# A change to a kernel

A Trainium2 kernel in Tile. Each change is traced through the code before it is run; then its result is given, and at the end why.

## The inputs

From the reference program:

~~~python
D_MODEL = 1024
BATCH = 1
SEQ = 2048
DEPTH = 1
GLA_HEADS = 4
GLA_DK = 64
GLA_DV = 128
GLA_GATE_RANK = 16
GLA_GATE_TAU = 16.0
GLA_CHUNK = 64
GLA_QK = GLA_HEADS * GLA_DK
GLA_V = GLA_HEADS * GLA_DV
ATTN_HEADS = 8
ATTN_HEAD_DIM = 64
ATTN_DIM = ATTN_HEADS * ATTN_HEAD_DIM
DILATED_PAIRS = ((128, 1), (512, 4), (2048, 16))
ATTN_BLOCK = 128
MIX_WIDTH = GLA_V + ATTN_DIM
IN_SPLITS = (GLA_QK, GLA_QK, GLA_V, GLA_V, GLA_GATE_RANK, ATTN_DIM, ATTN_DIM, ATTN_DIM)
IN_WIDTH = sum(IN_SPLITS)
D_FF = 2816
CONV_WIDTH = 3
N_MOD = 6
EPS = 1e-6
kernel_name = "hybrid_gla_dilated_attn_convffn_block"
_drawn_inputs = setup_inputs
def setup_inputs(seed: int = 0) -> dict:
    key = jax.random.key(seed)
    ks = jax.random.split(key, 17)
    f32 = jnp.float32
    L = DEPTH
    def nrm(k, shape, scale):
        return jax.random.normal(k, shape, f32) * scale
    return {
        "x": nrm(ks[0], (BATCH, SEQ, D_MODEL), 1.0),
        "c": nrm(ks[1], (BATCH, D_MODEL), 1.0),
        "w_ada": nrm(ks[2], (L, D_MODEL, N_MOD * D_MODEL), 0.5 * D_MODEL ** -0.5),
        "b_ada": nrm(ks[3], (L, N_MOD * D_MODEL), 0.02),
        "norm1_g": 1.0 + nrm(ks[4], (L, D_MODEL), 0.02),
        "w_in": nrm(ks[5], (L, D_MODEL, IN_WIDTH), D_MODEL ** -0.5),
        "gla_w_gate": nrm(ks[6], (L, GLA_GATE_RANK, GLA_QK), GLA_GATE_RANK ** -0.5),
        "gla_b_gate": nrm(ks[7], (L, GLA_QK), 0.02),
        "gla_norm_g": 1.0 + nrm(ks[8], (L, GLA_DV), 0.02),
        "q_norm_g": 1.0 + nrm(ks[9], (L, ATTN_HEAD_DIM), 0.02),
        "k_norm_g": 1.0 + nrm(ks[10], (L, ATTN_HEAD_DIM), 0.02),
        "w_out": nrm(ks[11], (L, MIX_WIDTH, D_MODEL), MIX_WIDTH ** -0.5),
        "norm2_g": 1.0 + nrm(ks[12], (L, D_MODEL), 0.02),
        "w_up": nrm(ks[13], (L, D_MODEL, 2 * D_FF), D_MODEL ** -0.5),
        "conv_w": nrm(ks[14], (L, CONV_WIDTH, 2 * D_FF), CONV_WIDTH ** -0.5),
        "conv_b": nrm(ks[15], (L, 2 * D_FF), 0.02),
        "w_down": nrm(ks[16], (L, D_FF, D_MODEL), D_FF ** -0.5),
    }
def setup_inputs(seed=0):
    import zlib
    import numpy as np
    out = dict(_drawn_inputs(seed))
    spreads = {}
    factors = {'norm1_g': 8.0,
     'gla_b_gate': 8.0,
     'gla_norm_g': 8.0,
     'q_norm_g': 8.0,
     'k_norm_g': 8.0,
     'norm2_g': 8.0,
     'conv_b': 8.0}
    for name, (base, spread) in spreads.items():
        noise = np.random.default_rng([zlib.crc32(name.encode()), seed]).standard_normal(out[name].shape)
        drawn = base * np.exp(spread * noise) if base else spread * noise
        out[name] = __import__('jax').numpy.asarray(drawn.astype(out[name].dtype))
    for name, factor in factors.items():
        out[name] = (out[name] * factor).astype(out[name].dtype)
    return out
~~~

## The kernel

This version passes the check below. Parts that the changes do not touch are left out, as marked.

~~~python
import math
from contextlib import ExitStack
import numpy as np
import concourse.bass as bass
import concourse.tile as tile
from concourse import mybir
from concourse.masks import make_identity
F32 = mybir.dt.float32
F32R = mybir.dt.float32r
U32 = mybir.dt.uint32
AF = mybir.ActivationFunctionType
ALU = mybir.AluOpType
AX = mybir.AxisListType
PSUM = bass.MemoryType.PSUM
DRAM = bass.MemoryType.DRAM
P = 128
T = 512
NCH = 4
KD = 8
NF = 22
EPS = 1e-6
BIG = 1e30
GATE = 6
FIRST = (0, 1, 2, 3)
LEAD = 1
ORDER0 = "g0 g1 g2 g3 V0 q0 q1 W0 q2 q3 V1 q4 q5 q6 q7 W1".split()
ORDER = "W0 V0 q0 q1 q2 g0 q3 V1 q4 g1 q5 q6 g2 q7 g3 W1".split()
CONST_COLS = {}
TC = dict(schedule_with_timeline_sim=True)
# ... lines 30 to 33 left out
    def win(t, d):
        far = np.where(half == 0, -P, 64)[:, None] + np.arange(64)[None, :]
        mid = np.broadcast_to(np.arange(-64, 64)[None, :], (P, P))
        rel = t[:, None] - np.concatenate([far, mid, far], 1)
        b = np.where((rel >= 0) & (rel <= P), -float(d) * rel, -BIG)
        return np.concatenate([b, np.where(half[:, None] == 0, -BIG, b[:, 0:64])], 1)
# ... lines 40 to 64 left out
def mask_table():
    p = np.arange(P) % 32
    q = np.arange(32)
    ms = []
    for s in (16, 8, 4, 2, 1):
        same = p[:, None] // (2 * s) == q[None, :] // (2 * s)
        ms.append(same & (p[:, None] % (2 * s) < s) & (q[None, :] % (2 * s) >= s))
    return np.ascontiguousarray(np.concatenate(ms, 1).astype(np.uint32))
def scale_table():
    h = 2 * np.arange(4)[None, :] + np.arange(P)[:, None] // 64
    return 0.125 * 2.0 ** (h + 1.0)
def sum_table():
    p = np.arange(P)
    blk = (p[:, None] // 64 == p[None, :] // 64) / 64.0
    tri = (p[:, None] <= p[None, :]) / 16.0
    return np.ascontiguousarray(np.concatenate([blk, tri], 1).astype(np.float32))
CONSTS = const_table()
SUMS = sum_table()
MASKS = mask_table()
TABS = (KD, KD, 48, 1, 1, 132, 44, 4)
def beside(a, na, b, nb):
    acc = 0.0
    done = object()
    for _ in b:
        acc += na / nb
        while acc >= 1.0:
            acc -= 1.0
            if next(a, done) is done:
                acc = -1e9
    for _ in a:
        pass
def along(a, na, b, nb):
    acc = 0.0
    done = object()
    for _ in b:
        acc += na / nb
        while acc >= 1.0:
            acc -= 1.0
            if next(a, done) is done:
                acc = -1e9
        yield
    for _ in a:
        pass
def chain(*gs):
    for g in gs:
        yield from g
class K:
    def __init__(self, tc, A, ctx):
        self.tc, self.nc, self.A, self.ctx = tc, tc.nc, A, ctx
        pool = lambda name, bufs, **kw: ctx.enter_context(tc.tile_pool(name=name, bufs=bufs, **kw))
# ... lines 115 to 123 left out
        self.at = pool("at", 1)
# ... lines 125 to 130 left out
    def cload(self, name, shape, dt=F32):
        t = self.const.tile(list(shape), dt, name=name + "_sb")
        self.loads.append(self.nc.sync.dma_start(t, self.A[name]))
        return t
    def C(self, name):
        o, n = CONST_COLS[name]
        return self.ct[:, o:o + n]
    def pa(self, name="psa"):
        return self.psa.tile([P, T], F32, name="psa")
    def pg(self):
        return self.psg.tile([P, T], F32, name="psg")
    @property
    def dq(self):
        return self.nc.gpsimd if self.planned else self.nc.sync
    def copy(self, out, in_):
        self.evac += 1
        if self.evac % 2:
            self.nc.scalar.copy(out, in_)
        else:
            self.nc.vector.tensor_copy(out, in_)
    def consts(self):
        nc, A = self.nc, self.A
        self.ct = self.const.tile(list(CONSTS.shape), F32, name="consts_sb")
# ... lines 154 to 156 left out
        self.halo = self.const.tile([P, 44, 2], F32, name="halo")
        raw = self.at.tile([P, T], F32, name="graw", tag="pt", bufs=5)
        self.gw = self.const.tile([96, 256], F32R, name="gw")
# ... lines 160 to 169 left out
        self.blk = self.const.tile([P, P], F32R, name="blk")
        self.tri = self.const.tile([P, P], F32R, name="tri")
        sums = self.at.tile([P, T], F32, name="sums", tag="pt", bufs=5)
# ... lines 173 to 175 left out
        self.st = self.const.tile([P, 4, P], F32, name="state")
        nc.vector.memset(self.st, 0.0)
        self.sb = []
        for i in range(2):
            t = self.const.tile([P, 4, P], F32, name=f"sbd{i}")
            nc.vector.memset(t, 0.0)
            self.sb.append(t)
    def scratch(self):
        d = lambda n, s: self.dr.tile(list(s), F32, name=n)
        self.D = []
        for c in range(NCH):
            self.D.append(dict(
                gq=d(f"gq{c}", [2, P, T]), gk=d(f"gk{c}", [2, P, T]), gv=d(f"gv{c}", [T, T]), rg=d(f"rg{c}", [T, T]),
                la=d(f"la{c}", [T, 256]),
                q=d(f"q{c}", [4, P, T]), qn=d(f"qn{c}", [4, P, T]), k=d(f"k{c}", [4, P, T]), kn=d(f"kn{c}", [4, P, T]), k4=d(f"k4{c}", [4, P, T]), v=d(f"v{c}", [4, T, P]),
                y=d(f"y{c}", [8, P, T]), x1=d(f"x1{c}", [8, P, T])))
    def wslot(self, src, n=1024):
        nc = self.nc
        raw = self.wraw.tile([P, 1088], F32, name="wraw")
        ld = self.dq.dma_start(raw[:, :n], src)
        if self.held:
            self.tie(ld, self.held.pop())
        hi = self.whi.tile([P, 1088], F32R, name="whi")
        lo = self.wlo.tile([P, 1088], F32R, name="wlo")
        nc.scalar.copy(hi[:, :n], raw[:, :n])
        nc.vector.tensor_tensor(lo[:, :n], raw[:, :n], hi[:, :n].bitcast(F32), op=ALU.subtract)
        return hi, lo
    def wblock(self, src, k, m):
        hi, lo = self.wslot(src, k * m)
        vh = hi[:, :k * m].rearrange("p (k m) -> p k m", k=k)
        vl = lo[:, :k * m].rearrange("p (k m) -> p k m", k=k)
        return [(vh[:, i], vl[:, i]) for i in range(k)]
# ... lines 208 to 221 left out
        def down(g):
            n = min(4, NF - 4 * g)
            yield from (("w_down", (4 * g + q,), n, 1024 // n) for q in range(n))
        def ffn(c):
            for g in range(6):
                for f in range(4 * g, min(4 * g + 4, NF)):
                    yield from (("w_up", (f + NF * half,), KD, P) for half in range(2))
                if g:
                    yield from down(g - 1)
            if c == NCH - 1:
                yield from down(5)
# ... lines 233 to 241 left out
    def weights(self, name, *idx, ahead=3):
        while len(self.wready) <= self.wpos + ahead and self.wleft:
            n, i, k, m = self.wleft.pop(0)
            self.wready.append(((n, i), self.wblock(self.A[n][i], k, m)))
        key, w = self.wready[self.wpos]
        assert key == (name, idx), (key, name, idx)
        self.wready[self.wpos] = None
        self.wpos += 1
        return w
    def mm3(self, ps, ws, hs, first=True, shared=False):
        nc = self.nc
        n = len(ws)
        for k in range(n):
            (wh, wl), (hh, hl) = ws[k], hs[k]
            nc.tensor.matmul(ps, wh, hh, start=first and k == 0, stop=False, skip_group_check=shared)
            nc.tensor.matmul(ps, wh, hl, start=False, stop=False, skip_group_check=shared)
            self.lastmm = nc.tensor.matmul(ps, wl, hh, start=False, stop=k == n - 1, skip_group_check=shared)
        self.hist.append((n, self.lastmm))
    def ada_setup(self):
        nc, c = self.nc, self.A["c"]
        self.cond = self.const.tile([P, 1024], F32, name="cond")
# ... lines 263 to 267 left out
        self.qgs = self.const.tile([P, 4], F32, name="qgs")
        self.kgs = self.const.tile([P, 1], F32, name="kgs")
        self.ones = self.const.tile([P, P], F32R, name="ones")
        nc.vector.memset(self.ones.bitcast(F32), 1.0 / 1024)
        self.eps = self.const.tile([P, 1], F32, name="eps")
        nc.vector.memset(self.eps, EPS)
        th = self.at.tile([P, 1024], F32, name="th", tag="v4", bufs=1)
        tanh = nc.scalar.activation(th, self.cond, AF.Tanh, scale=0.5)
        pre = nc.scalar.preload_act_table_set("natural_log_exp_and_others")
        self.tc.add_manual_dep(pre.ins, tanh.ins.name, mybir.DependencyInfo(mybir.DependencyClass.Sync, mybir.DependencyReason.DATA))
# ... lines 278 to 280 left out
        self.mod = self.const.tile([P, 48], F32, name="mod")
        self.G1 = self.const.tile([P, KD], F32, name="G1")
        self.G2 = self.const.tile([P, KD], F32, name="G2")
    def tie(self, inst, to):
        self.tc.add_manual_dep(inst.ins, to.ins.name, mybir.DependencyInfo(mybir.DependencyClass.Sync, mybir.DependencyReason.DATA))
    def after(self, inst):
        self.tc.add_manual_dep(inst.ins, self.gate_ins.ins.name, mybir.DependencyInfo(mybir.DependencyClass.Sync, mybir.DependencyReason.DATA))
    def soon(self, inst, n=20):
        for m, mm in reversed(self.hist):
            n -= m
            if n < 0:
                break
        self.tc.add_manual_dep(inst.ins, mm.ins.name, mybir.DependencyInfo(mybir.DependencyClass.Sync, mybir.DependencyReason.DATA))
    def ada_load(self, b, raws, q=None):
        n = 1024 // len(raws)
        for i, raw in enumerate(raws):
            (q or self.nc.sync).dma_start(raw, self.A["w_ada"][b][:, i * n:(i + 1) * n])
        return b, raws
    def ada(self, b, raws):
        n = 1024 // len(raws)
        m = self.mod[:, b:b + 1]
        for i, raw in enumerate(raws):
            self.last = self.nc.vector.tensor_tensor_reduce(raw, raw, self.cond[:, i * n:(i + 1) * n], 0.5, m if i else self.ba[:, b:b + 1], ALU.mult, ALU.add, m)
        self.ada_end(b)
    def ada_end(self, b):
        nc = self.nc
        m = self.mod[:, b:b + 1]
        for j, G, g in ((1, self.G1, self.n1), (4, self.G2, self.n2)):
            if b // KD == j:
                k = b % KD
                nc.vector.scalar_tensor_tensor(G[:, k:k + 1], m, 1.0, g[:, k:k + 1], op0=ALU.add, op1=ALU.mult)
    def ada_late(self):
# ... lines 313 to 316 left out
        for n in range(len(parts) + 2):
            if n < len(parts):
                b, j = parts[n]
                raw = self.gp.tile([P, T], F32, name="wada", tag=("ghi", "glo")[j])
# ... lines 321 to 324 left out
            if n >= 2:
# ... lines 326 to 328 left out
                self.tc.add_manual_dep(t.ins, self.lastmm.ins.name, mybir.DependencyInfo(mybir.DependencyClass.Sync, mybir.DependencyReason.DATA))
# ... lines 330 to 332 left out
    def load_x(self, c):
        xs = []
        for k in range(KD):
            t = self.xp.tile([P, T], F32, name="x")
            self.dq.dma_start(t, self.A["xT"][c, k])
            xs.append(t)
        return xs
    def newton(self, y, v, n):
        nc = self.nc
        t = self.gp.tile([P, T], F32, name="nwt", tag="ghi")[:, :n]
        nc.vector.scalar_tensor_tensor(t, v, self.eps[:, 0:1], y, op0=ALU.add, op1=ALU.mult)
        nc.vector.tensor_tensor(t, t, y, op=ALU.mult)
        nc.vector.scalar_tensor_tensor(y, t, -3.0, y, op0=ALU.add, op1=ALU.mult)
    def norm_stats(self, src, step=False):
        acc = None
        for k in range(KD):
            acc = self.square(acc, src(k))
        return self.norm_end(acc, step)
    def square(self, acc, x, sq=None):
        nc = self.nc
        if sq is None:
            sq = self.tmp.tile([P, T], F32, name="sq", bufs=3)
        nc.scalar.activation(sq, x, AF.Square)
        if acc is None:
            acc = self.tmp.tile([P, T], F32, name="rstd", bufs=2)
            nc.vector.tensor_copy(acc, sq)
        else:
            nc.vector.tensor_tensor(acc, acc, sq, op=ALU.add)
        return acc
    def norm_end(self, acc, step=False, split=False, more=()):
        nc = self.nc
        ms = self.pa()
        if split:
            hi, lo = (self.tmp.tile([P, T], F32R, name="sq", bufs=3) for _ in range(2))
# ... lines 367 to 373 left out
        rstd = self.tmp.tile([P, T], F32, name="rstd", bufs=2)
        nc.scalar.activation(rstd, ms, AF.Ln, bias=self.eps)
        nc.scalar.activation(rstd, rstd, AF.Exp, scale=-0.5)
        if step:
            t = self.tmp.tile([P, T], F32, name="sq", bufs=3)
# ... lines 379 to 382 left out
        return rstd
    def norm_mod(self, src, rstd, G, sh, keep=False):
        return [self.norm_mod1(src(k), k, rstd, G, sh, keep) for k in range(KD)]
    def norm_mod1(self, x, k, rstd, G, sh, keep=False):
        nc = self.nc
        t = self.tmp.tile([P, T], F32, name="sq", bufs=3) if keep else x
        nc.vector.scalar_tensor_tensor(t, x, G[:, k:k + 1], rstd, op0=ALU.mult, op1=ALU.mult)
        hi = self.hp.tile([P, T], F32R, name="hhi")
        nc.scalar.activation(hi, t, AF.Identity, bias=sh[:, k:k + 1])
        lo = self.hp.tile([P, T], F32R, name="hlo")
        nc.vector.scalar_tensor_tensor(lo, t, sh[:, k:k + 1], hi.bitcast(F32), op0=ALU.add, op1=ALU.subtract)
        return hi, lo
    def norm_mod0(self, x, k, rstd, G, sh):
        nc = self.nc
        nc.vector.scalar_tensor_tensor(x, x, G[:, k:k + 1], rstd, op0=ALU.mult, op1=ALU.mult)
        hi = self.hp.tile([P, T], F32R, name="hhi")
        nc.scalar.activation(x, x, AF.Identity, bias=sh[:, k:k + 1])
        nc.scalar.copy(hi, x)
        lo = self.hp.tile([P, T], F32R, name="hlo")
        nc.vector.tensor_tensor(lo, x, hi.bitcast(F32), op=ALU.subtract)
        return hi, lo
    def proj(self, c, hs, hook=None, done=()):
        nc, A, D = self.nc, self.A, self.D[c]
        put_off = c == NCH - 1
        def stage(tag=None):
            if tag:
                return self.up.tile([P, T], F32, name="stg", tag=tag)
            return self.xp.tile([P, T], F32, name="stg", tag="x")
        def chan(b):
            w = self.weights("w_ch", b)
            ps = self.pg()
            self.mm3(ps, w, hs)
            return ps
        def qk(b):
            ps = done[4 + b] if 4 + b in done else chan(4 + b)
            sq = self.gp.tile([P, T], F32, name="sq", tag="ghi")
            nc.scalar.activation(sq, ps, AF.Square)
            sh, sl = (self.gp.tile([P, T], F32R, name="sqr", tag="glo") for _ in range(2))
# ... lines 421 to 433 left out
            o4 = self.up.tile([P, T], F32, name="o4", tag="y0")
# ... lines 435 to 438 left out
            else:
                nc.vector.tensor_copy(o4.rearrange("p (r m) -> p r m", r=4), o.rearrange("p (m r) -> p r m", r=4))
                self.dq.dma_start(D["k4"][b % 4], o4)
                o16 = self.up.tile([P, T], F32, name="o16", tag="y1")
# ... lines 443 to 445 left out
        def glaqk(b):
            s = stage()
            scale = 0.125 if b < 2 else 1.0
            if c == 0 and b < LEAD:
                nc.vector.tensor_tensor(s, done[b], self.rstd0, op=ALU.mult)
                nc.scalar.activation(s, s, AF.Identity, scale=scale, bias=self.shw[:, b:b + 1])
            else:
                nc.scalar.activation(s, done[b] if b in done else chan(b), AF.Copy, scale=scale)
            self.dq.dma_start(D["gq" if b < 2 else "gk"][b % 2], s)
            yield
        gl = self.at.tile([P, 4, 16], F32, name="gl", bufs=1)
# ... lines 457 to 517 left out
        def stores(g):
            for i, _ in enumerate(g):
                if late and i == 0:
                    next(late.pop(), None)
                yield
# ... lines 523 to 528 left out
    def gate(self, c, gl):
# ... lines 530 to 533 left out
        glr = self.at.tile([P, T], F32R, name="glr", tag="pt", bufs=5)
# ... lines 535 to 540 left out
        for a in range(2):
# ... lines 542 to 546 left out
            t = self.up.tile([P, T], F32, name="gt", tag="y1")
# ... lines 548 to 556 left out
    def gla(self, c, a):
        nc, D = self.nc, self.D[c]
        t2 = lambda name, bufs=1: self.at.tile([P, T], F32, name=name, tag=name, bufs=bufs)
        tk = slice(a * 256, a * 256 + 256)
        gt = self.at.tile([P, NCH, T], F32, name="kt", bufs=2)
# ... lines 562 to 567 left out
        gx = self.at.tile([P, 1536], F32, name="sx", bufs=2)
        gv, rg = gx[:, 0:1024], [gx[:, 1024:1536], self.at.tile([P, T], F32, name="rg1", bufs=2)]
# ... lines 570 to 572 left out
        lh, ll = (self.at.tile([P, T], F32R, name=n, tag="pt", bufs=5) for n in ("lh", "ll"))
# ... lines 574 to 584 left out
        def scores(pair):
            for e in range(2):
                sp = self.pa()
                R = slice(64 * e, 64 * e + 64)
                for o, (kh, qh, lvl) in zip((0, 256), pair):
                    m, w = {64: ([0], 64), 32: ([0, 64], 32)}.get(lvl, ([0, 32, 64, 96], 32))
                    for n in range(4):
                        for j in m:
                            k0 = n * P + j
                            q0 = k0 + (w if lvl >= 32 else 0)
                            nc.tensor.matmul(sp[j:j + w, o + n * w:o + (n + 1) * w], kh[R, k0:k0 + w], qh[R, q0:q0 + w], start=True, stop=True)
                for o, (kh, qh, lvl) in zip((0, 256), pair):
                    src = sp[:, o:o + P].rearrange("p (n q) -> p n q", q=32)
                    if lvl == 64:
                        off.append(sp[:, o:o + 256])
                    elif lvl == 32:
                        for j in (0, 64):
                            nc.scalar.copy(a32[j:j + 32, e], src[j:j + 32])
                    elif lvl:
                        i = (16, 8, 4, 2, 1).index(lvl)
                        nc.vector.copy_predicated(av[:, e], self.mk[:, i * 32:(i + 1) * 32][:, None, :].to_broadcast([P, 4, 32]), src)
                    else:
                        nc.vector.tensor_tensor(av[:, e], src, self.C("id32")[:, None, :].to_broadcast([P, 4, 32]), op=ALU.mult)
        def prep(s):
            n = T // (2 * s)
            bv = b.rearrange("p (n t) -> p n t", n=n)
            df, qh = t2("pt", 5), t2("pt", 5)
            dv = df.rearrange("p (n t) -> p n t", n=n)
            nc.vector.tensor_tensor(dv, bv, bv[:, :, s - 1:s].to_broadcast([P, n, 2 * s]), op=ALU.subtract)
            nc.scalar.activation(dv[:, :, 0:s], dv[:, :, 0:s], AF.Exp, scale=-1.0)
            nc.scalar.activation(dv[:, :, s:], dv[:, :, s:], AF.Exp)
            nc.vector.tensor_tensor(qh, gq, df, op=ALU.mult)
            nc.vector.tensor_tensor(df, gk, df, op=ALU.mult)
            return df, qh, s
        first = (gk, gq, 0)
# ... lines 620 to 652 left out
        ss = self.at.tile([P, 2, 4], F32, name="gss", bufs=2)
        jk = t2("pt", 5)
        os = []
        for s in range(2):
            sb = self.sb[s]
            o = self.pa()
            for hd in range(4):
# ... lines 660 to 662 left out
                nc.tensor.matmul(o[:, hd * P:(hd + 1) * P], sb[:, hd], gv[:, s * T + hd * P:s * T + (hd + 1) * P], start=False, stop=True)
            up = self.pa()
            for hd in range(4):
                h, e = hd // 2, hd % 2
                nc.tensor.matmul(up[64 * e:64 * e + 64, h * P:(h + 1) * P], ke[:, (h * 2 + s) * P + 64 * e:(h * 2 + s) * P + 64 * e + 64], gv[:, s * T + hd * P:s * T + (hd + 1) * P], start=True, stop=True)
            for hd in range(4):
                h, e = hd // 2, hd % 2
                r = slice(64 * e, 64 * e + 64)
                last = h * 256 + s * P + P - 1
                nc.vector.scalar_tensor_tensor(self.st[r, hd], self.st[r, hd], eb[r, last:last + 1], up[r, h * P:(h + 1) * P], op0=ALU.mult, op1=ALU.add)
            for hd in range(4):
                nc.scalar.activation(jk[:, hd * P:(hd + 1) * P], o[:, hd * P:(hd + 1) * P], AF.Square, accum_out=ss[:, s, hd:hd + 1])
            os.append(o)
            yield
        nc.scalar.activation(ss, ss, AF.Ln, bias=self.eps, scale=1.0 / P)
        nc.scalar.activation(ss, ss, AF.Exp, scale=-0.5)
        ys = []
# ... lines 680 to 685 left out
        for s in range(2):
            ps = self.pa()
            for hd in range(4):
                nc.tensor.transpose(ps[:, hd * P:(hd + 1) * P], ys[s][:, hd * P:(hd + 1) * P], self.C("id"))
            st = t2("stage", 2)
            self.copy(st, ps)
            nc.sync.dma_start(D["y"][0:4].rearrange("h p n -> p h n")[:, :, (2 * a + s) * P:(2 * a + s + 1) * P], st.rearrange("p (h n) -> p h n", h=4))
        yield
    def attn_first(self, c, hp):
        nc, D = self.nc, self.D
        kt = self.at.tile([P, NCH, T], F32, name="kt", bufs=2)
        for i in range(c + 1):
            nc.sync.dma_start(kt[:, i], D[i]["k"][hp])
        qf = self.at.tile([P, T], F32, name="qf", tag="stage", bufs=2)
        nc.sync.dma_start(qf, D[c]["q"][hp])
        return kt, qf
    def attn(self, c, hp, ready):
# ... lines 703 to 705 left out
        qn = self.at.tile([P, T], F32, name="qn", tag="pt", bufs=5)
        nc.sync.dma_start(qn, D[c]["qn"][hp])
        kw = self.at.tile([P, 13 * P], F32, name="kw", tag="kt", bufs=2)
# ... lines 709 to 715 left out
        v1 = self.at.tile([P, 8, P], F32, name="v1", bufs=1)
        m1, f1 = v1[:, 0:4], v1[:, 4:8].rearrange("p i (h n) -> p i h n", h=2)
        vc, vp = D[c]["v"][hp], D[c - 1]["v"][hp] if c else None
        if c:
            nc.sync.dma_start(m1[0:64, 0], vp[448:512])
            nc.sync.dma_start(m1[64:P, 0], vc[0:64])
        else:
            nc.sync.dma_start(m1[:, 0], vc[0:P])
        nc.sync.dma_start(m1[:, 1:4], vc[64:448].rearrange("(b p) n -> p b n", p=P))
        for R, N in ((slice(0, 64), slice(0, 64)), (slice(64, P), slice(64, P))):
            b = vc.rearrange("(b h p) n -> h p b n", h=2, p=64)[:, :, :, N]
            nc.sync.dma_start(f1[R, 1:4, 0], b[0][:, 0:3])
            nc.sync.dma_start(f1[R, 0 if c else 1:4, 1], b[1][:, 0 if c else 1:4])
            if c:
                nc.sync.dma_start(f1[R, 0, 0], vp[384:448, N])
        yield
        md = self.at.tile([P, 2, 2, 3, 4], F32, name="md", bufs=2)
        mx, dn = md[:, 0], md[:, 1]
        s16 = [self.at.tile([P, T], F32, name="s16", bufs=2) for _ in range(2)]
        H = [slice(0, 64), slice(64, P)]
        def scores(q, key, first, bias, out, g):
            ps = [[self.pa(), self.pa()] for _ in range(2)]
            at = lambda i, hh, z, n: ps[i // 2][hh][:, i % 2 * 256 + z:i % 2 * 256 + z + n]
            for i in range(4):
                for z in range(2):
                    for hh in range(2):
                        if first(i):
                            runs = ((0, P, 0),)
                        elif hh == z:
                            runs = ((64, P, 64 * hh), (192 * z, 64, P - P * hh))
                        else:
                            runs = ((64 * z, 192, 0),)
                        for k0, n, o in runs:
                            nc.tensor.matmul(at(i, hh, o, n)[H[z]], q(H[hh], i, z), key(H[hh], i, k0, n), start=True, stop=True, skip_group_check=True)
            for i in range(4):
                for hh in range(2):
                    lo, n = span(i, hh, first)
                    o, b = out[:, i, lo:lo + n], bias[:, 64 - 64 * hh:256 - 64 * hh]
                    a = at(i, hh, 0, n)
                    if first(i):
                        o, a = (t.rearrange("p (a n) -> p a n", a=2) for t in (o, a))
                        b = bias.rearrange("p (a n) -> p a n", n=64)[:, 2::2]
                    TTR(o, a, b, mx[:, hh, g, i:i + 1])
        span = lambda i, hh, first: (256 * hh, P) if first(i) else (192 * hh, 192)
        TTR = lambda out, i0, i1, acc: nc.vector.tensor_tensor_reduce(out, i0, i1, 1.0, -3.0e38, ALU.add, ALU.max, acc)
        def soft(t, hh, g, i, lo, hi):
            h = 2 * hp + hh
            nc.scalar.activation(t[:, lo:hi], t[:, lo:hi], AF.Exp, bias=nm[:, hh, g, i:i + 1], scale=2.0 ** -(h + 1), accum_out=dn[:, hh, g, i:i + 1])
        nm = self.at.tile([P, 2, 3, 4], F32, name="nm", bufs=2)
        slp = self.C("slp")[:, 24 * hp:24 * hp + 24].rearrange("p (a g i) -> p a g i", a=2, g=3)
        def turn(n, b0, part, to):
            ps = self.pa()
            for i in range(b0, 4):
                nc.tensor.transpose(ps[:n, i * P:(i + 1) * P], part(i), self.C("id"))
            self.copy(to, ps[:n, b0 * P:].rearrange("p (r n) -> p r n", n=P))
        def turns(t, first):
            for k in range(3):
                n = slice(k * P, (k + 1) * P)
                b0 = sum(map(first, range(4))) if k == 1 else 0
                if b0 < 4:
                    turn(P, b0, lambda i: t[:, i, n], t[:, b0:, n])
        def exps(g, part):
            nc.vector.scalar_tensor_tensor(nm[:, :, g], mx[:, :, g], -1.0, slp[:, :, g], op0=ALU.mult, op1=ALU.mult)
            for hh in range(2):
                for i in range(4):
                    soft(*part(hh, i))
        pss = [self.pa(), self.pa()]
        for r4 in range(4):
            for j in range(4):
                for hh in range(2):
                    r = 4 * j + r4
                    nc.tensor.matmul(pss[hh][32 * j:32 * j + 32, r4 * nk:(r4 + 1) * nk], qf[H[hh], P * r4 + j:P * (r4 + 1):4], kt[H[hh], 0:c + 1, 32 * r:32 * r + 32], start=True, stop=True, skip_group_check=True)
        for hh in range(2):
            for r4 in range(4):
                TTR(s16[hh][:, r4 * nk:(r4 + 1) * nk], pss[hh][:, r4 * nk:(r4 + 1) * nk], self.C("b16")[:, P - nk:P], mx[:, hh, 0, r4:r4 + 1])
        v16 = self.at.tile([P, 16, P], F32, name="v16", tag="kt", bufs=2)
# ... lines 792 to 794 left out
        s4, sn = (self.at.tile([P, 4, 384], F32, name="sx", bufs=2) for _ in range(2))
        z4 = lambda i: not c
        z1 = lambda i: not (c or i)
        off = lambda first, i: P if first(i) else 0
        scores(lambda R, r, z: qf[R, r * P + 64 * z:r * P + 64 * z + 64],
               lambda R, r, k0, n: k4[R, r].rearrange("p w m -> p (w m)")[:, k0 + off(z4, r):k0 + off(z4, r) + n], z4, self.C("b4"), s4, 1)
        exps(0, lambda hh, i: (s16[hh], hh, 0, i, i * nk, (i + 1) * nk))
        yield
        scores(lambda R, b, z: qn[R, b * P + 64 * z:b * P + 64 * z + 64],
               lambda R, b, k0, n: k1[R, b * P + k0 + off(z1, b):b * P + k0 + off(z1, b) + n], z1, self.C("b1"), sn, 2)
        ends = lambda i, hh, first: (lambda lo, n: (lo, lo + n))(*span(i, hh, first))
        exps(1, lambda hh, i: (s4[:, i], hh, 1, i, *ends(i, hh, z4)))
        v4 = self.at.tile([P, 8, P], F32, name="v4", bufs=1)
        m4, f4 = v4[:, 0:4], v4[:, 4:8].rearrange("p i (h n) -> p i h n", h=2)
        by4 = lambda v: v.rearrange("(m r) n -> m r n", r=4)
        if c:
            nc.sync.dma_start(m4[0:64], by4(vp)[64:P])
            nc.sync.dma_start(m4[64:P], by4(vc)[0:64])
            for R, N in ((slice(0, 64), slice(0, 64)), (slice(64, P), slice(64, P))):
                nc.sync.dma_start(f4[R, :, 0], by4(vp)[0:64, :, N])
                nc.sync.dma_start(f4[R, :, 1], by4(vc)[64:P, :, N])
        else:
            nc.sync.dma_start(m4, by4(vc))
        yield
        exps(2, lambda hh, i: (sn[:, i], hh, 2, i, *ends(i, hh, z1)))
        if hp < 3:
            ready.append(self.attn_first(c, hp + 1))
        mv = md.rearrange("p q h g r -> p (q h) g r")[:, :, 2]
        x4 = [P, 4, 4, 4]
        xm = self.at.tile(x4, F32, name="xm", bufs=2)
        nc.vector.tensor_tensor(xm, mv[:, :, None, :].to_broadcast(x4), self.C("s1")[:, None, :, None].to_broadcast(x4), op=ALU.mult)
        yield
        ps = self.pa()
        nc.tensor.matmul(ps[:, 0:64], self.C("x1"), xm.rearrange("p a r b -> p (a r b)"), start=True, stop=True)
        m4d = md.rearrange("p q h g r -> p (q h) g r")[:, :, 1]
        nc.tensor.matmul(ps[:, 64:80], self.C("h4"), m4d, start=True, stop=True, skip_group_check=True)
        xm = self.at.tile(x4, F32, name="xm", bufs=2)
        nc.vector.tensor_tensor(xm, ps[:, 0:64].rearrange("p (a r b) -> p a r b", r=4, b=4), self.C("s4")[:, None, None, :].to_broadcast(x4), op=ALU.mult)
        nc.vector.tensor_reduce(mv, xm, AX.X, ALU.add)
        nc.vector.tensor_copy(m4d, ps[:, 64:80].rearrange("p (a r) -> p a r", r=4))
        M = self.at.tile([P, 2, 4], F32, name="M", bufs=2)
        nc.vector.tensor_reduce(M, mx.rearrange("p h g r -> p h r g"), AX.X, ALU.max)
        f = self.at.tile([P, 2, 3, 4], F32, name="f", bufs=2)
# ... lines 838 to 840 left out
        nc.vector.tensor_tensor(dn, dn, f, op=ALU.mult)
        nc.vector.tensor_reduce(M, dn.rearrange("p h g r -> p h r g"), AX.X, ALU.add)
        nc.vector.reciprocal(M, M)
        nc.vector.tensor_tensor(f, f, M[:, :, None, :].to_broadcast([P, 2, 3, 4]), op=ALU.mult)
        x2 = [P, 2, 4, 4]
        xm = self.at.tile(x4, F32, name="xm", bufs=2)[:, 0:2]
        nc.vector.tensor_tensor(xm, f[:, :, 2][:, :, None, :].to_broadcast(x2), self.C("s4")[:, None, :, None].to_broadcast(x2), op=ALU.mult)
        for hh in range(2):
            turn(nk, 0, lambda i: s16[hh][:, i * nk:(i + 1) * nk], s16[hh][:nk].rearrange("p (r n) -> p r n", n=P))
        yield
        ps = self.pa()
        nc.tensor.matmul(ps[:, 0:32], self.C("x4"), xm.rearrange("p a b r -> p (a b r)"), start=True, stop=True)
        nc.tensor.matmul(ps[:, 32:40], self.C("p4"), f[:, :, 1], start=True, stop=True, skip_group_check=True)
        nc.vector.tensor_copy(f[:, :, 1], ps[:, 32:40].rearrange("p (a r) -> p a r", r=4))
        def scale(t, g, first):
            for hh in range(2):
                for i in range(4):
                    lo, hi = ends(i, hh, first)
                    nc.vector.tensor_scalar(t[:, i, lo:hi], t[:, i, lo:hi], f[:, hh, g, i:i + 1], None, op0=ALU.mult)
        scale(s4, 1, z4)
        xm = self.at.tile(x4, F32, name="xm", bufs=2)[:, 0:2]
        nc.vector.tensor_tensor(xm, ps[:, 0:32].rearrange("p (a b r) -> p a b r", b=4, r=4), self.C("s1")[:, None, None, :].to_broadcast(x2), op=ALU.mult)
        nc.vector.tensor_reduce(f[:, :, 2], xm, AX.X, ALU.add)
        scale(sn, 2, z1)
        def weigh(out, g):
            t = self.at.tile([P, T], F32, name="pt", tag="pt", bufs=5)
            v = lambda t: t.rearrange("p (r h n) -> p r h n", r=4, h=2)
            nc.vector.tensor_tensor(v(t), v(out), f[:, :, g].rearrange("p h r -> p r h")[:, :, :, None].to_broadcast([P, 4, 2, 64]), op=ALU.mult)
            return t
        cols = lambda r4, hh: slice((2 * r4 + hh) * 64, (2 * r4 + hh + 1) * 64)
        turns(s4, z4)
        yield
        turns(sn, z1)
        yield
        O16 = self.pa()
        for hh in range(2):
            for r4 in range(4):
                for j in range(4):
                    nc.tensor.matmul(O16[32 * j:32 * j + 32, cols(r4, hh)], s16[hh][:nk, r4 * P + 32 * j:r4 * P + 32 * j + 32], v16[:nk, 4 * j + r4, H[hh]], start=True, stop=True, skip_group_check=True)
        O = self.pa()
        first = [True, True]
        def add(hh, out, lhsT, rhs):
            nc.tensor.matmul(out, lhsT, rhs, start=first[hh], stop=False, skip_group_check=True)
            first[hh] = False
        o4 = lambda hh, r4: O[H[hh]].rearrange("p (j r h l) -> p r h l j", j=4, r=4, h=2)[:, r4]
        o1 = lambda hh, b: O[H[hh]].rearrange("p (r b h l) -> p b h l r", r=16, b=4, h=2)[:, b]
        for o, t, vm in ((o4, s4, m4), (o1, sn, m1)):
            for i in range(4):
                for hh in range(2):
                    add(hh, o(hh, i), vm[:, i, H[hh]], t[:, i, 256 * hh:256 * hh + P])
        for o, t, vf, only in ((o4, s4, f4, z4), (o1, sn, f1, z1)):
            for i in range(4):
                for z in range(2):
                    for hh in range(2):
                        if not only(i):
                            add(hh, o(hh, i)[:, z], vf[H[hh], i, z], t[H[hh], i, P + 64 * z:P + 64 * z + 64])
        acc = weigh(O16, 0)
        yield
        O16 = self.pa()
        for r4 in range(4):
            nc.tensor.transpose(O16[:, r4 * P:(r4 + 1) * P], acc[:, r4 * P:(r4 + 1) * P], self.C("id"))
        st = self.at.tile([P, T], F32, name="stage", bufs=2)
        nc.scalar.copy(st.rearrange("p (l j r) -> p r j l", j=4, r=4), O16.rearrange("p (r j l) -> p r j l", r=4, j=4))
        nc.vector.tensor_tensor(st.rearrange("p (l r) -> p r l", r=16), O.rearrange("p (r l) -> p r l", r=16), st.rearrange("p (l r) -> p r l", r=16), op=ALU.add)
        nc.sync.dma_start(D[c]["y"][4 + hp], st)
        yield
    def mix(self, c):
        for a in range(2):
            yield from self.gla(c, a)
        ready = []
        for hp in range(4):
            yield from self.attn(c, hp, ready)
    def outproj(self, c):
        nc, A = self.nc, self.A
        hs = []
        for k in range(KD):
            t = self.tmp.tile([P, T], F32, name="sq", bufs=3)
            ld = self.dq.dma_start(t, self.D[c]["y"][k])
            self.soon(ld)
            if c or k > 5:
                hi, lo = (self.hp.tile([P, T], F32R, name=n) for n in ("hhi", "hlo"))
            elif k == 5:
                hi, lo = (self.up.tile([P, T], F32R, name=n, tag=n) for n in ("y0", "y1"))
            else:
                hi, lo = (self.gp.tile([P, T], F32R, name=n, tag=n) for n in ("ghi", "glo"))
            nc.scalar.copy(hi, t)
            nc.vector.tensor_tensor(lo, t, hi.bitcast(F32), op=ALU.subtract)
            hs.append((hi, lo))
        x1 = self.load_x(c)
        for cb in range(KD):
            ps = self.pg()
            self.mm3(ps, self.weights("w_out", cb), hs)
            nc.vector.scalar_tensor_tensor(x1[cb], ps, self.mod[:, 16 + cb:17 + cb], x1[cb], op0=ALU.mult, op1=ALU.add)
            yield
        self.x1[c] = x1
        rstd = self.norm_stats(lambda k: x1[k], not c)
        yield from self.tail
        self.h2[c] = self.norm_mod(lambda k: x1[k], rstd, self.G2, self.mod[:, 24:32], True)
    def ffn(self, c):
        nc, A = self.nc, self.A
# ... lines 941 to 943 left out
        for gi, grp in enumerate(groups + [None]):
            gs = []
            if grp is not None:
                for f in grp:
                    ys = []
                    for half in range(2):
# ... lines 950 to 952 left out
                        y = self.up.tile([P, T], F32, name=f"y{half}")
                        nc.scalar.activation(y, ps, AF.Identity, bias=self.cb[:, b:b + 1], scale=self.cw[:, 2, b:b + 1])
                        nc.vector.scalar_tensor_tensor(y[:, 1:], ps[:, :T - 1], self.cw[:, 1, b:b + 1], y[:, 1:], op0=ALU.mult, op1=ALU.add)
                        nc.vector.scalar_tensor_tensor(y[:, 2:], ps[:, :T - 2], self.cw[:, 0, b:b + 1], y[:, 2:], op0=ALU.mult, op1=ALU.add)
                        if c > 0:
                            nc.vector.scalar_tensor_tensor(y[:, :1], self.halo[:, b, 1:2], self.cw[:, 1, b:b + 1], y[:, :1], op0=ALU.mult, op1=ALU.add)
                            nc.vector.scalar_tensor_tensor(y[:, :2], self.halo[:, b], self.cw[:, 0, b:b + 1], y[:, :2], op0=ALU.mult, op1=ALU.add)
                        if c < NCH - 1:
                            nc.scalar.copy(self.halo[:, b], ps[:, T - 2:])
                        ys.append(y)
                        yield
                    th = self.up.tile([P, T], F32, name="th", bufs=1)
# ... lines 965 to 967 left out
                    ghi = self.gp.tile([P, T], F32R, name="ghi", tag="ghi")
                    nc.scalar.copy(ghi, ys[1])
                    glo = self.gp.tile([P, T], F32R, name="glo", tag="glo")
# ... lines 971 to 979 left out
    def down(self, c, gj, pgs):
# ... lines 981 to 984 left out
        for q in range(1024 // cols):
            w = self.weights("w_down", gj * 4 + q)
            for cc in range(cols // P):
# ... lines 988 to 990 left out
                if gj == 5 and defer:
                    x1 = self.up.tile([P, T], F32, name="x1", tag=f"y{cb % 2}")
# ... lines 993 to 1001 left out
    def run(self):
# ... lines 1003 to 1008 left out
        two = self.at.tile([P, 2048], F32, name="w0", tag="kt", bufs=2)
        ring = self.at.tile([P, 2048], F32, name="ring", tag="kt", bufs=2)
        ws, rows = [two[:, 0:1024], two[:, 1024:2048]], []
        sx = lambda: self.at.tile([P, 1536], F32, name="sx", bufs=2)
        s0, s1 = sx(), sx()
        homes = [[s0[:, 0:1024]], [s1[:, 0:1024]], [self.at.tile([P, T], F32, name="rg1", bufs=2) for _ in range(2)], [s0[:, 1024:], s1[:, 1024:]],
                 [ring[:, 0:1024]], [ring[:, 1024:]], [self.at.tile([P, 1024], F32, name="wada", tag="v4", bufs=1)], [self.wlo.tile([P, 1088], F32, name="wlo")[:, 0:1024]]]
        for k in range(KD):
# ... lines 1017 to 1019 left out
            if k < 5:
                raws = [self.gp.tile([P, T], F32, name="wada", tag=t) for t in ("ghi", "glo")]
            else:
                raws = [sx()[:, 0:1024] if k < 7 else self.wlo.tile([P, 1088], F32, name="wlo")[:, 0:1024]]
            if k < len(FIRST):
                if k > 1:
                    ws.append(self.whi.tile([P, 1088], F32, name="whi")[:, 0:1024])
# ... lines 1027 to 1032 left out
        sqs = [self.tmp.tile([P, T], F32, name="sq", bufs=3) for _ in range(5, KD)]
# ... lines 1034 to 1037 left out
        def products(k, bs, x):
            for b in bs:
                w = ws[FIRST.index(b)][:, k * P:(k + 1) * P]
                self.lastmm = nc.tensor.matmul(done[b], w, x, start=k == 0, stop=k == KD - 1, skip_group_check=True)
        for k in range(KD):
            self.ada(*rows[k][0])
            g = self.at.tile([P, T], F32, name="xg", tag=("pt", "s16", "stage")[(k > 4) + (k > 6)], bufs=5 if k < 5 else 2)
# ... lines 1045 to 1059 left out
        self.shw = self.const.tile([P, LEAD], F32, name="shw")
        nc.vector.tensor_scalar(self.shw, ps[:, 0:LEAD], 0.125, None, op0=ALU.mult)
        self.consts()
        def src(c):
            def f(k):
                t = self.tmp.tile([P, T], F32, name="sq", bufs=3)
                ld = self.dq.dma_start(t, self.A["xT"][c, k])
                if c == 1:
                    self.after(ld)
                return t
            return f
# ... lines 1071 to 1073 left out
        def begin(c):
            hs.append(self.norm_mod(src(c), rstd[c], self.G1, self.mod[:, 0:8]))
        def proj(c):
            yield from self.proj(c, hs.pop(), (lambda: begin(c + 1)) if c < 3 else None, () if c else done)
        def stats(c):
            acc = None
            xs = [src(c)(0)]
            yield
            for k in range(KD):
                if k + 1 < KD:
                    xs.append(src(c)(k + 1))
                yield
                acc = self.square(acc, xs[k], xs[k])
            yield
            rstd[c] = self.norm_end(acc, split=True)
            yield
        def ahead(c):
            return along(stats(c), 11, proj(c - 1), 18)
# ... lines 1092 to 1100 left out
def pack_blocks(w, cols):
    Kk, N = w.shape
    return w.reshape(Kk // P, P, N // cols, cols).transpose(2, 1, 0, 3).reshape(N // cols, P, (Kk // P) * cols)
def pack_down(w):
    out = []
    for g in range(6):
        n = 4 if g < 5 else 2
        out.append(pack_blocks(w[g * 512:g * 512 + n * P], 1024 // n))
    return np.concatenate(out)
def pack_tok(x):
    return x.T.reshape(KD, P, NCH, T).transpose(2, 0, 1, 3)
def colv(v):
    return v.reshape(-1, P).T
# ... lines 1114 to 1131 left out
def kernel(**inputs):
# ... lines 1133 to 1136 left out
    A = {n: nc.dram_tensor(f"in_{n}_dram", a.shape, mybir.dt.from_np(a.dtype), kind="ExternalInput").ap() for n, a in arrs.items()}
    A["outT"] = nc.dram_tensor("out_0_dram", (NCH, KD, P, T), F32, kind="ExternalOutput").ap()
# ... lines 1139 to 1145 left out
~~~

## The check

Each version is built for the chip and then run in the instruction-level simulator with its race detector on. The run must end, and the outputs must be finite and agree with the reference within bounds. A version can fail by a data race, a semaphore race, a deadlock, NaN or inf, wrong values, a read of memory that it has not written, or a refusal by the build. The simulator fills memory that was never written with NaN and refuses most reads of bytes that still belong to an earlier tile. Tile gives a tile its slot at its first write; tiles of one tag take their slots in the order in which the code first writes them, while other ready work may be reordered; a deadlock over slots is found when the kernel is built. The race detector takes semaphore waits and drains, with what follows from them, as order. Queue order serves between TensorE's matmuls and transposes, except in the row-tile case below; on another engine it does not order a compute instruction's write after an earlier compute instruction's read, whatever the distance. It also counts as data races, when nothing orders them, two engines on one PSUM bank and 32-partition quadrant, reads included; two matmuls from different row tiles of one tiling mode into one bank and quadrant; and two Pool instructions in which different Q7 cores both read or both write the same 16 partitions, the cores being counted from each operand's start partition. A wait on an engine's compute instruction covers its earlier compute instructions. Most reads of SBUF or PSUM bytes last written under another tensor's name are refused, padding included.

## Change 1, to the kernel above

~~~diff
--- before.py
+++ after.py
@@ -722,7 +722,7 @@
         else:
             nc.sync.dma_start(m1[:, 0], vc[0:P])
         nc.sync.dma_start(m1[:, 1:4], vc[64:448].rearrange("(b p) n -> p b n", p=P))
-        for R, N in ((slice(0, 64), slice(0, 64)), (slice(64, P), slice(64, P))):
+        for R, N in ((slice(0, 64), slice(64, P)), (slice(64, P), slice(0, 64))):
             b = vc.rearrange("(b h p) n -> h p b n", h=2, p=64)[:, :, :, N]
             nc.sync.dma_start(f1[R, 1:4, 0], b[0][:, 0:3])
             nc.sync.dma_start(f1[R, 0 if c else 1:4, 1], b[1][:, 0 if c else 1:4])
@@ -741,22 +741,24 @@
                     for hh in range(2):
                         if first(i):
                             runs = ((0, P, 0),)
-                        elif hh == z:
-                            runs = ((64, P, 64 * hh), (192 * z, 64, P - P * hh))
+                        elif place(hh, g) == z:
+                            runs = ((64, P, 64 * z), (192 * z, 64, P - P * z))
                         else:
                             runs = ((64 * z, 192, 0),)
                         for k0, n, o in runs:
                             nc.tensor.matmul(at(i, hh, o, n)[H[z]], q(H[hh], i, z), key(H[hh], i, k0, n), start=True, stop=True, skip_group_check=True)
             for i in range(4):
                 for hh in range(2):
-                    lo, n = span(i, hh, first)
-                    o, b = out[:, i, lo:lo + n], bias[:, 64 - 64 * hh:256 - 64 * hh]
+                    lo, n = span(i, hh, first, g)
+                    b0 = 64 - 64 * place(hh, g)
+                    o, b = out[:, i, lo:lo + n], bias[:, b0:b0 + 192]
                     a = at(i, hh, 0, n)
                     if first(i):
                         o, a = (t.rearrange("p (a n) -> p a n", a=2) for t in (o, a))
                         b = bias.rearrange("p (a n) -> p a n", n=64)[:, 2::2]
                     TTR(o, a, b, mx[:, hh, g, i:i + 1])
-        span = lambda i, hh, first: (256 * hh, P) if first(i) else (192 * hh, 192)
+        place = lambda hh, g: hh if g == 1 else 1 - hh
+        span = lambda i, hh, first, g: (256 * place(hh, g), P) if first(i) else (192 * place(hh, g), 192)
         TTR = lambda out, i0, i1, acc: nc.vector.tensor_tensor_reduce(out, i0, i1, 1.0, -3.0e38, ALU.add, ALU.max, acc)
         def soft(t, hh, g, i, lo, hi):
             h = 2 * hp + hh
@@ -802,8 +804,8 @@
         yield
         scores(lambda R, b, z: qn[R, b * P + 64 * z:b * P + 64 * z + 64],
                lambda R, b, k0, n: k1[R, b * P + k0 + off(z1, b):b * P + k0 + off(z1, b) + n], z1, self.C("b1"), sn, 2)
-        ends = lambda i, hh, first: (lambda lo, n: (lo, lo + n))(*span(i, hh, first))
-        exps(1, lambda hh, i: (s4[:, i], hh, 1, i, *ends(i, hh, z4)))
+        ends = lambda *a: (lambda lo, n: (lo, lo + n))(*span(*a))
+        exps(1, lambda hh, i: (s4[:, i], hh, 1, i, *ends(i, hh, z4, 1)))
         v4 = self.at.tile([P, 8, P], F32, name="v4", bufs=1)
         m4, f4 = v4[:, 0:4], v4[:, 4:8].rearrange("p i (h n) -> p i h n", h=2)
         by4 = lambda v: v.rearrange("(m r) n -> m r n", r=4)
@@ -816,7 +818,7 @@
         else:
             nc.sync.dma_start(m4, by4(vc))
         yield
-        exps(2, lambda hh, i: (sn[:, i], hh, 2, i, *ends(i, hh, z1)))
+        exps(2, lambda hh, i: (sn[:, i], hh, 2, i, *ends(i, hh, z1, 2)))
         if hp < 3:
             ready.append(self.attn_first(c, hp + 1))
         mv = md.rearrange("p q h g r -> p (q h) g r")[:, :, 2]
@@ -855,7 +857,7 @@
         def scale(t, g, first):
             for hh in range(2):
                 for i in range(4):
-                    lo, hi = ends(i, hh, first)
+                    lo, hi = ends(i, hh, first, g)
                     nc.vector.tensor_scalar(t[:, i, lo:hi], t[:, i, lo:hi], f[:, hh, g, i:i + 1], None, op0=ALU.mult)
         scale(s4, 1, z4)
         xm = self.at.tile(x4, F32, name="xm", bufs=2)[:, 0:2]
@@ -877,23 +879,26 @@
             for r4 in range(4):
                 for j in range(4):
                     nc.tensor.matmul(O16[32 * j:32 * j + 32, cols(r4, hh)], s16[hh][:nk, r4 * P + 32 * j:r4 * P + 32 * j + 32], v16[:nk, 4 * j + r4, H[hh]], start=True, stop=True, skip_group_check=True)
-        O = self.pa()
-        first = [True, True]
-        def add(hh, out, lhsT, rhs):
-            nc.tensor.matmul(out, lhsT, rhs, start=first[hh], stop=False, skip_group_check=True)
-            first[hh] = False
+        O, O1 = self.pa(), self.pa()
+        first = [True] * 4
+        def add(o, hh, out, lhsT, rhs):
+            k = 2 * (o is o1) + hh
+            nc.tensor.matmul(out, lhsT, rhs, start=first[k], stop=False, skip_group_check=True)
+            first[k] = False
         o4 = lambda hh, r4: O[H[hh]].rearrange("p (j r h l) -> p r h l j", j=4, r=4, h=2)[:, r4]
-        o1 = lambda hh, b: O[H[hh]].rearrange("p (r b h l) -> p b h l r", r=16, b=4, h=2)[:, b]
-        for o, t, vm in ((o4, s4, m4), (o1, sn, m1)):
+        o1 = lambda hh, b: O1[H[hh]].rearrange("p (r b h l) -> p b h l r", r=16, b=4, h=2)[:, b]
+        for o, t, vm, g in ((o4, s4, m4, 1), (o1, sn, m1, 2)):
             for i in range(4):
                 for hh in range(2):
-                    add(hh, o(hh, i), vm[:, i, H[hh]], t[:, i, 256 * hh:256 * hh + P])
-        for o, t, vf, only in ((o4, s4, f4, z4), (o1, sn, f1, z1)):
-            for i in range(4):
-                for z in range(2):
+                    c0 = 256 * place(hh, g)
+                    add(o, hh, o(hh, i), vm[:, i, H[hh]], t[:, i, c0:c0 + P])
+        for i in range(4):
+            for z in range(2):
+                for o, t, vf, only, g in ((o4, s4, f4, z4, 1), (o1, sn, f1, z1, 2)):
                     for hh in range(2):
+                        R = H[place(hh, g)]
                         if not only(i):
-                            add(hh, o(hh, i)[:, z], vf[H[hh], i, z], t[H[hh], i, P + 64 * z:P + 64 * z + 64])
+                            add(o, hh, o(hh, i)[:, z], vf[R, i, z], t[R, i, P + 64 * z:P + 64 * z + 64])
         acc = weigh(O16, 0)
         yield
         O16 = self.pa()
@@ -901,6 +906,7 @@
             nc.tensor.transpose(O16[:, r4 * P:(r4 + 1) * P], acc[:, r4 * P:(r4 + 1) * P], self.C("id"))
         st = self.at.tile([P, T], F32, name="stage", bufs=2)
         nc.scalar.copy(st.rearrange("p (l j r) -> p r j l", j=4, r=4), O16.rearrange("p (r j l) -> p r j l", r=4, j=4))
+        nc.vector.tensor_tensor(st.rearrange("p (l r) -> p r l", r=16), O1.rearrange("p (r l) -> p r l", r=16), st.rearrange("p (l r) -> p r l", r=16), op=ALU.add)
         nc.vector.tensor_tensor(st.rearrange("p (l r) -> p r l", r=16), O.rearrange("p (r l) -> p r l", r=16), st.rearrange("p (l r) -> p r l", r=16), op=ALU.add)
         nc.sync.dma_start(D[c]["y"][4 + hp], st)
         yield
~~~

### Trace

1. The hunks, in order.
- `f1` loads: partitions `R` = 0:64 now take DRAM columns 64:128, and partitions 64:128 take columns 0:64. The tile is `v1`, and the destinations are unchanged.
- `scores`: runs, span and bias window follow `place(hh, g)`, which is `hh` for g = 1 and `1 - hh` for g = 2.
- `ends`, both `exps` calls and `scale`: pass `g` to `span`.
- Output matmuls: a second `psa` tile `O1` takes the `sn` group, `first` has four entries, and the far loops of `s4` and `sn` are interleaved with operand partitions `H[place(hh, g)]`.
- One more VectorE add, `O1 + st` into `st`.

2. Names. `place` is bound after `def scores` but before its first call. `o1` is bound after `def add` but before the loops that call it. `g` becomes a loop variable of `attn`, and `R`, already a name of `attn`, is assigned inside the far loop. `exps`, `scale`, `weigh` and `scores` take `g` as a parameter, and the score lambdas take `R` as one, so nothing picks up the loop values. For g = 1, `place` is the identity, and the branch runs only when `hh == z`, so `64 * z` equals the old `64 * hh`. The `s4` path keeps its indices.

3. Do scores and bias line up for g = 2? `win` orders the bias as `[far, mid, far]`: columns 0:64, 64:192, 192:256. The key window is 0:64 (far for z = 0), 64:192 (mid), 192:256 (far for z = 1).
- hh = 0, place 1, z = 0: else branch, keys 0:192 at offset 0, giving far then mid.
- hh = 0, z = 1: mid at offset 64, keys 192:256 at offset `P - P` = 0, giving far then mid.
- For hh = 0, `b0` = 0 selects bias 0:192 (far, mid), and the span is (192, 192).
- hh = 1, place 0, z = 0: mid at 0, keys 0:64 at offset 128.
- hh = 1, z = 1: keys 64:256 at 0, giving mid then far.
- For hh = 1, `b0` = 64 selects bias 64:256 (mid, far), and the span is (0, 192).
All 192 columns that `TTR` reads are written on both halves. The bias is `-float(d) * rel` with no head term. The head enters through `h = 2 * hp + hh` and `slp`, both still indexed by `hh`.

4. The first block, c = 0 and i = 0. The run is `(0, P, 0)`. hh = 0 lands in `sn[:, 0, 256:384]` and hh = 1 in `sn[:, 0, 0:128]`. The bias is reassigned to blocks `2::2` for either head. Columns 128:256 stay unwritten. `turns` starts k = 1 at `b0` = 1, and `if not only(i)` skips the far matmuls of that block, so those bytes are never read.

5. Statistics. `TTR` writes `mx[:, hh, 2, i]`. `soft` works on `ends(i, hh, z1, 2)`, and `scale(sn, 2, z1)` multiplies the same range by `f[:, hh, 2, i]`. For hh = 0 and a middle block all three use 192:384. The lines forming `f` from `mx` are left out, and the diff changes no index of `md`.

6. Do values meet the right probabilities? After `turns(sn, z1)`, block columns 0:128 hold the mid keys of place 0, which is head 1. Columns 256:384 hold the mid keys of place 1, which is head 0. Columns 128:256 hold place 0's far keys on partitions 0:64 and place 1's on 64:128.
- Mid, hh = 0: `c0` = 256 with `m1[:, i, 0:64]`, head 0 against head 0.
- Far, hh = 0: `R = H[1]`, and the swapped load puts DRAM columns 0:64 on those partitions.
- Far, hh = 1: `R = H[0]`, which holds columns 64:128.
The token rows of the loads are the same for both `R`. For c = 0, `f1[R, 0]` is not loaded, and i = 0 is skipped. For c = 3, `f1[R, 0, 0]` comes from `vp[384:448, N]` and `f1[R, 0, 1]` from `b[1][:, 0]`. Heads and keys agree.

7. Written-bits of `O1`. The Trainium skill's page "PSUM — Partial Sum Buffer" states that a starting matmul clears the bits over its bank and the quadrants it writes. Later matmuls overwrite where the bit is clear and add where it is set. Here k = 2 and k = 3 start once each, at i = 0, on partitions 0:64 and 64:128. These are disjoint quadrants, so neither start wipes the other group. The mid matmuls for b = 0..3 each cover 16·2·4 = 128 distinct columns, 512 in all, and they overwrite. The far matmuls then add. `O` is filled the same way by `o4` with k = 0 and 1. Both banks are fully written before they are read.

8. Do different row tiles meet in one bank and quadrant? The far matmuls have K = 64 and M = 64. For one (i, z) the sequence is:
- `O[0:64]` from row 0
- `O[64:128]` from row 64
- `O1[0:64]` from row 64
- `O1[64:128]` from row 0
On every trip each bank half has a single row tile. The line `O, O1 = self.pa(), self.pa()` gives two live tiles, hence two banks, so row 0 and row 64 never share `O[0:64]`. The mid matmuls span all 128 rows in another tiling mode, which the check leaves to queue order. In `scores`, bank `ps[i // 2][hh]` still receives only row tile `hh`.

9. Operand legality. The Trainium skill's page "TensorE: Matmul & The Clock Gate" requires the row position to match the start of `lhsT` and `rhs`, and the column position to match the output start, at 0, 32, 64 or 96. Both operands are sliced by the same `R`, and positions (64, 0) and (0, 64) qualify. The new add has one PSUM input, `O1`, and one SBUF input, all fp32 and starting at partition 0.

10. Neighbours of the new add. ScalarE reads the second `O16` and writes `st`. VectorE then reads `O1` and `st`, then `O` and `st`. These are read-after-write edges on the tile `st`, for which Tile emits waits, and the store follows the last add. ScalarE and VectorE touch three different banks. No block with waits was removed.

11. PSUM slots. The `bufs` of `psa` is left out. In the output matmuls the peak is now three tiles: the first `O16`, `O` and `O1`. The first `O16` is freed by `weigh`, which needs only its matmuls, `f` and a `pt` slot. The second `O16` then makes three again. `gla` may already hold three together: both `os` entries live until after the `ss` activations, and `up` of s = 1 is written beside them. It also holds two across a `yield`. The new demand is likely met too, and no reader of the first `O16` depends on a later `psa` tile.

12. Weighing. The swap is applied consistently to scores, bias, exponentials, scaling and values. Only the order of the fp32 sums changes. The riskiest new access is the crossed far matmul, row 64 into partitions 0:64, and it is closed by the separate `O1` tile. The remaining doubt is the unseen `psa` count against interleaved work. The version is expected to pass.

Verdict before the run: it passes the check (chance of passing: 88 in 100).

### Result

The version passed the check. It also gave the right result on a Trainium2 chip.

## Why change 1 passed

A near version failed with a data race:

~~~text
PsumBankConflict: PSUM bank conflict (core 0): PE WRITE(psa_10223) and the earlier PE WRITE(psa_10223) both use PSUM bank 5, partitions 0-31, and nothing orders them: the earlier instruction is PE instruction #5530 and engine PE is only synchronized with PE instructions through #5480. PSUM collision: two Tensor Engine matmuls from different row tiles (stationary operands at SBUF partitions 0 and 64, tiling mode 64x64) write the same PSUM bank quadrant (partitions 0-63 and 0-63) without ordering. The PE array runs different row tiles of one tiling mode concurrently; on trn2 this is NRT error 1004 (PSUM_COLLISION) at 4 or more fp32 columns per matmul and silently wrong sums at 1-2 columns.
[cut]
~~~

From that version to this one:

~~~diff
--- before.py
+++ after.py
@@ -880,11 +880,12 @@
                 for j in range(4):
                     nc.tensor.matmul(O16[32 * j:32 * j + 32, cols(r4, hh)], s16[hh][:nk, r4 * P + 32 * j:r4 * P + 32 * j + 32], v16[:nk, 4 * j + r4, H[hh]], start=True, stop=True, skip_group_check=True)
-        O = self.pa()
-        first = [True, True]
+        O, O1 = self.pa(), self.pa()
+        first = [True] * 4
         def add(o, hh, out, lhsT, rhs):
-            nc.tensor.matmul(out, lhsT, rhs, start=first[hh], stop=False, skip_group_check=True)
-            first[hh] = False
+            k = 2 * (o is o1) + hh
+            nc.tensor.matmul(out, lhsT, rhs, start=first[k], stop=False, skip_group_check=True)
+            first[k] = False
         o4 = lambda hh, r4: O[H[hh]].rearrange("p (j r h l) -> p r h l j", j=4, r=4, h=2)[:, r4]
-        o1 = lambda hh, b: O[H[hh]].rearrange("p (r b h l) -> p b h l r", r=16, b=4, h=2)[:, b]
+        o1 = lambda hh, b: O1[H[hh]].rearrange("p (r b h l) -> p b h l r", r=16, b=4, h=2)[:, b]
         for o, t, vm, g in ((o4, s4, m4, 1), (o1, sn, m1, 2)):
             for i in range(4):
@@ -906,4 +907,5 @@
         st = self.at.tile([P, T], F32, name="stage", bufs=2)
         nc.scalar.copy(st.rearrange("p (l j r) -> p r j l", j=4, r=4), O16.rearrange("p (r j l) -> p r j l", r=4, j=4))
+        nc.vector.tensor_tensor(st.rearrange("p (l r) -> p r l", r=16), O1.rearrange("p (r l) -> p r l", r=16), st.rearrange("p (l r) -> p r l", r=16), op=ALU.add)
         nc.vector.tensor_tensor(st.rearrange("p (l r) -> p r l", r=16), O.rearrange("p (r l) -> p r l", r=16), st.rearrange("p (l r) -> p r l", r=16), op=ALU.add)
         nc.sync.dma_start(D[c]["y"][4 + hp], st)
~~~

The exposed place is the far-key output matmuls, which have 64 rows and 64 columns. With `R = H[place(hh, g)]`, head 0 reads `s4` from SBUF partition 0 and `sn` from partition 64, and both products go to output partitions 0:64. The Trainium skill's page "PSUM — Partial Sum Buffer" states the rule: different row tiles may not write one bank and quadrant together, and software must order them. The check lets queue order serve between matmuls except in this case.

The near version built both `o4` and `o1` on `O`. Its message names stationary operands at partitions 0 and 64, mode 64x64, both writing partitions 0-63 of bank 5. The message gives no source lines, but in the printed code only the `s4` and `sn` far matmuls for `hh` = 0 fit it, and the repair puts those two on separate tiles. Message and page agree. In the kernel before the change one `O` was safe, because `vf[H[hh], i, z]` tied each output half to one row tile.

`O, O1 = self.pa(), self.pa()` with `o1` on `O1` gives each bank half one row tile again. `first = [True] * 4` starts each of the four halves once, and the added `tensor_tensor` folds `O1` into `st`. The chip run gave the right result.

The trace in hindsight. Step 8 decided it: it listed the four far matmuls by row tile and bank half and closed the crossed pair with the separate `O1` tile, which is exactly the conflict the near version hit. Steps 3, 6 and 7 recount correctly, including 16·2·4 = 128 columns per mid matmul and 512 in all. Step 5 rested on the left-out lines forming `f`. Step 11 rested on the left-out `bufs` of `psa` and argued from the three tiles of `gla`; the clean build settles that doubt and the one left open in step 12.

To carry over. When a change moves the SBUF start partition of 64-row matmul operands, list for each PSUM bank and quadrant which row tiles of that tiling mode write it. Two row tiles of one tiling mode on one bank and quadrant need separate PSUM tiles, different quadrants, a common row tile or an explicit order, and where each matmul writes only one half of a new tile, each half gets its own starting matmul, as here, unless the tile is first memset to 0 and no matmul starts.
